# A change to a kernel

A Trainium2 kernel in Tile. Each change is traced through the code before it is run; then its result is given, and at the end why.

## The inputs

From the reference program:

~~~python
D_MODEL = 1024
BATCH = 1
SEQ = 2048
DEPTH = 1
EPS = 1e-6
N_HEADS_ATT = 8
N_KV_HEADS = 2
HEAD_DIM_ATT = 64
GROUP_SIZE = N_HEADS_ATT // N_KV_HEADS
WINDOW = 128
BLOCK = 128
N_HEADS_M = 4
HEAD_DIM_M = 128
CHUNK = 128
CONV_WIDTH = 3
ATT_Q = N_HEADS_ATT * HEAD_DIM_ATT
ATT_KV = N_KV_HEADS * HEAD_DIM_ATT
M_W = N_HEADS_M * HEAD_DIM_M
MIX_WIDTH = ATT_Q + M_W
N_GATES = 4 * N_HEADS_M
IN_SIZES = [ATT_Q, ATT_KV, ATT_KV, M_W, M_W, M_W, M_W, N_GATES]
IN_COLS = int(sum(IN_SIZES))
IN_SPLITS = [int(s) for s in np.cumsum(IN_SIZES)[:-1]]
D_FF = ((8 * D_MODEL // 3 + 255) // 256) * 256
N_MOD = 6
kernel_name = "hymba_style_attn_mlstm_encoder_layer"
_drawn_inputs = setup_inputs
def setup_inputs(seed: int = 0) -> dict:
    key = jax.random.key(seed)
    ks = jax.random.split(key, 20)
    nrm = lambda k, shape, scale: jax.random.normal(k, shape, jnp.float32) * scale
    gain = lambda k, shape: 1.0 + 0.02 * jax.random.normal(k, shape, jnp.float32)
    fb = jnp.linspace(3.0, 6.0, N_HEADS_M, dtype=jnp.float32)
    b_gates = jnp.concatenate([
        nrm(ks[8], (DEPTH, N_HEADS_M), 0.1),
        fb + nrm(ks[9], (DEPTH, N_HEADS_M), 0.1),
        nrm(ks[10], (DEPTH, N_HEADS_M), 0.1),
        fb + nrm(ks[11], (DEPTH, N_HEADS_M), 0.1),
    ], axis=-1)
    return {
        "x": nrm(ks[0], (BATCH, SEQ, D_MODEL), 1.0),
        "c": nrm(ks[1], (BATCH, D_MODEL), 1.0),
        "w_mod": nrm(ks[2], (DEPTH, D_MODEL, N_MOD * D_MODEL), D_MODEL ** -0.5),
        "b_mod": nrm(ks[3], (DEPTH, N_MOD * D_MODEL), 0.02),
        "g_norm1": gain(ks[4], (DEPTH, D_MODEL)),
        "w_in": nrm(ks[5], (DEPTH, D_MODEL, IN_COLS), D_MODEL ** -0.5),
        "conv_w": nrm(ks[6], (DEPTH, CONV_WIDTH, 2 * M_W), CONV_WIDTH ** -0.5),
        "conv_b": nrm(ks[7], (DEPTH, 2 * M_W), 0.02),
        "b_gates": b_gates,
        "sink": nrm(ks[12], (DEPTH, N_HEADS_ATT), 0.5),
        "g_attn_out": gain(ks[13], (DEPTH, ATT_Q)),
        "g_mlstm_out": gain(ks[14], (DEPTH, M_W)),
        "w_out": nrm(ks[15], (DEPTH, MIX_WIDTH, D_MODEL), MIX_WIDTH ** -0.5),
        "g_norm2": gain(ks[16], (DEPTH, D_MODEL)),
        "w_ffn_in": nrm(ks[17], (DEPTH, D_MODEL, 2 * D_FF), D_MODEL ** -0.5),
        "w_ffn_out": nrm(ks[18], (DEPTH, D_FF, D_MODEL), D_FF ** -0.5),
        "g_final": gain(ks[19], (D_MODEL,)),
    }
def setup_inputs(seed=0):
    import zlib
    import numpy as np
    out = dict(_drawn_inputs(seed))
    spreads = {}
    factors = {'g_norm1': 6.535,
     'conv_b': 200.0,
     'sink': 8.0,
     'g_attn_out': 63.798,
     'g_mlstm_out': 100.645,
     'g_norm2': 13.715,
     'g_final': 22.283}
    for name, (base, spread) in spreads.items():
        noise = np.random.default_rng([zlib.crc32(name.encode()), seed]).standard_normal(out[name].shape)
        drawn = base * np.exp(spread * noise) if base else spread * noise
        out[name] = __import__('jax').numpy.asarray(drawn.astype(out[name].dtype))
    for name, factor in factors.items():
        out[name] = (out[name] * factor).astype(out[name].dtype)
    return out
~~~

## The kernel

This version passes the check below. Parts that the changes do not touch are left out, as marked.

~~~python
import math
from collections import deque
from contextlib import ExitStack
from itertools import chain, islice
import concourse.bass as bass
import concourse.tile as tile
from concourse import mybir
from concourse.masks import make_identity
from concourse._compat import with_exitstack
F32 = mybir.dt.float32
F32R = mybir.dt.float32r
BF16 = mybir.dt.bfloat16
I32 = mybir.dt.int32
AF = mybir.ActivationFunctionType
ALU = mybir.AluOpType
MUL, ADD, SUB, MAX, MIN = ALU.mult, ALU.add, ALU.subtract, ALU.max, ALU.min
PSUM = bass.MemoryType.PSUM
DRAM = bass.MemoryType.DRAM
P = 128
T = 2048
D = 1024
KT = D // P
NT = T // P
NB = T // 512
DFF = 2816
HA, KV, HD = 8, 2, 64
HM = 4
EPS = 1e-6
NEG = -1e30
C_QA, C_KA, C_VA, C_QM, C_KM, C_VM, C_OM, C_G = 0, 512, 640, 768, 1280, 1792, 2304, 2816
# ... lines 31 to 35 left out
):
    nc = tc.nc
    pe, dve, act, pool, sp = nc.tensor, nc.vector, nc.scalar, nc.gpsimd, nc.sync
# ... lines 39 to 41 left out
    cp = ctx.enter_context(tc.tile_pool(name="const", bufs=1))
    dp = ctx.enter_context(tc.tile_pool(name="dram", bufs=1, space=DRAM))
    pp = ctx.enter_context(tc.tile_pool(name="psum", bufs=2, space=PSUM))
    def bank(tag, name):
        return pp.tile([P, 512], F32, tag=tag, name=name, bufs={"g": 2, "a": 2, "b": 1, "c": 2, "d": 1}[tag])
    def mm3(o, lh, ll, rh, rl, first, last):
        pe.matmul(o, lh, rh, start=first, stop=False)
        pe.matmul(o, lh, rl, start=False, stop=False)
        pe.matmul(o, ll, rh, start=False, stop=last)
    vst_d = dp.tile([T, KV, 2, HD], F32, name="vst_d")
    vaug_d = dp.tile([T, HM, 129], F32, name="vaug_d")
    qk_d = dp.tile([2, HM, NB, P, 512], F32, name="qk_d")
    qst_d = dp.tile([HA, P, T], F32, name="qst_d")
    kst_d = dp.tile([KV, 2, P, T], F32, name="kst_d")
    mxa_d = dp.tile([NT, 512, P], F32, name="mxa_d")
    mxm_d = dp.tile([HM, NT, P, P], F32, name="mxm_d")
    og_d = dp.tile([NT, HM, P, P], F32, name="og_d")
    x1_d = dp.tile([T, D], F32, name="x1_d")
    st_d = dp.tile([2, P], F32, name="st_d")
    rw_d = dp.tile([3, P], F32, name="rw_d")
    bc_d = dp.tile([HM, NT, 4, P], F32, name="bc_d")
    gate_d = dp.tile([2, D], F32, name="gate_d")
    hop_d = dp.tile([2, 7, 4, P, 512], F32, name="hop_d")
    a_d = dp.tile([7, DFF // P // 2, P, 2, 512], F32, name="a_d")
    ident = cp.tile([P, P], F32, name="ident")
    make_identity(nc, ident)
    ones_r = cp.tile([P, P], F32R, name="ones_r")
    dve.memset(ones_r.bitcast(F32), 1.0)
    ones = ones_r.bitcast(F32)
    cols = cp.tile([P, 112], F32, name="cols")
    sc_col = cp.tile([P, KT], F32, name="sc_col")
    mod = cp.tile([P, 6, KT], F32, name="mod")
    gs1 = cp.tile([P, KT], F32, name="gs1")
    gs2 = cp.tile([P, KT], F32, name="gs2")
    cvw = cp.tile([P, 3, KT], F32, name="cvw")
    cvb = cp.tile([P, KT], F32, name="cvb")
    gml = cp.tile([P, HM], F32, name="gml")
    O_C, O_G1, O_G2, O_CB, O_CW, O_BM, O_GA, O_GM = 0, 8, 16, 24, 32, 56, 104, 108
    def rsqrt(pl, v, n, d, tag, bufs=2):
        vv, hh, yi, a = (pl.tile([P, n], dt, tag=tag + i, name=tag + i, bufs=bufs)
                         for i, dt in (("v", F32), ("h", F32), ("y", I32), ("a", F32)))
        y = yi.bitcast(F32)
        dve.tensor_scalar(vv, v, 1.0 / d, EPS, MUL, ADD)
        dve.tensor_scalar(yi, vv.bitcast(I32), -0.5, 1597463007.0, MUL, ADD)
        dve.tensor_scalar(hh, vv, -0.5, None, MUL)
        for _ in range(3):
            dve.tensor_tensor(a, y, y, MUL)
            dve.tensor_tensor(a, a, hh, MUL)
            dve.scalar_tensor_tensor(y, a, 1.5, y, ADD, MUL)
        return y
    fill = deque()
    def pull(n=1):
        while n > 0 and fill:
            if next(fill[0], None) is None:
                fill.popleft()
            else:
                n -= 1
    def finish_fill(g):
        while any(f is g for f in fill):
            pull()
    def split(src, hi, lo):
        act.activation(hi, src, AF.Copy)
        dve.tensor_tensor(lo, src, hi.bitcast(F32), SUB)
    xs, s2s = ExitStack(), ExitStack()
    hp = ctx.enter_context(tc.tile_pool(name="big", bufs=1, side="left"))
    def big(i, name, shape=(P, 2, 512), dt=F32R):
        return hp.tile(list(shape), dt, tag=f"big{i}", name=name)
    class Kt:
        def __init__(self, n, name):
            self.t = [[big(8 * n + 4 * z + i, name) for i in range(4)] for z in range(2)]
        def __call__(self, z, k, sl=slice(None)):
            return self.t[z][k // 2][:, k % 2, sl]
    hT = []
    def normalised(pl, xt, on_act=False):
        ssq = pl.tile([P, 4], F32, tag="ssq", name="ssq")
        for i in range(4):
            jk = pl.tile([P, D], BF16, tag="junk", name="junk", bufs=1)
            act.activation(jk, xt[i], AF.Square, accum_out=ssq[:, i:i + 1])
        r = rsqrt(pl, ssq, 4, D, "rs")
        for i in range(4):
            if on_act:
                act.activation(xt[i], xt[i], AF.Copy, scale=r[:, i:i + 1])
            else:
                dve.tensor_scalar(xt[i], xt[i], r[:, i:i + 1], None, MUL)
    def turned(t, xt, k, tag, gs, shift):
        ps = bank(tag, "trn")
        for i in range(4):
            pe.transpose(ps[:, i * P:(i + 1) * P], xt[i][:, k * P:(k + 1) * P], ident)
        act.activation(t, ps, AF.Identity, bias=shift[:, k:k + 1], scale=gs[:, k:k + 1])
    def norm_block(pl, xt, gs, shift, dst):
        normalised(pl, xt)
        for k in range(KT):
            t = pl.tile([P, 512], F32, tag="ntmp", name="ntmp", bufs=2)
            turned(t, xt, k, "bd"[k % 2], gs, shift)
            dve.tensor_copy(dst(0, k), t)
            dve.tensor_tensor(dst(1, k), t, dst(0, k).bitcast(F32), SUB)
            yield True
    wm_slots = deque(range(8, 16))
    def load_mod(m, z):
        r = []
        for k in range(0, KT, 2):
            w = big(wm_slots[0], "wmod", (P, 2, 512), F32)
            wm_slots.rotate(-1)
            sp.dma_start(w, w_mod[k * P:(k + 2) * P, m * D + z * 512:m * D + (z + 1) * 512]
                         .rearrange("(k p) c -> p k c", p=P))
            r.append(w)
        return r
    def mod_sum(pl, m, z, ws_, n_pe):
        acc = pl.tile([P, 512], F32, tag="macc", name="macc")
        for k in range(n_pe, KT):
            w = ws_[k // 2][:, k % 2, :]
            if k == n_pe:
                dve.tensor_scalar(acc, w, sc_col[:, k:k + 1], None, MUL)
            else:
                dve.scalar_tensor_tensor(acc, w, sc_col[:, k:k + 1], acc, MUL, ADD)
        if n_pe:
            ps = bank("b", "modrow")
            for k in range(n_pe):
                pe.matmul(ps[:1, :], sc_col[:, k:k + 1], ws_[k // 2][:, k % 2, :], start=k == 0, stop=False)
            pe.matmul(ps[:1, :], ones[:, 0:1], acc, start=False, stop=True)
            row = pl.tile([1, 512], F32, tag="mrow", name="mrow", bufs=1)
            act.activation(row, ps[:1, :], AF.Copy)
            ps = bank("b", "modps")
            for k in range(4):
                pe.matmul(ps[:, k:k + 1], row[:, k * P:(k + 1) * P], ones[:1, 0:1], start=True, stop=True)
        else:
            ps = bank("d", "modps")
            for k in range(4):
                pe.matmul(ps[:, k:k + 1], acc[:, k * P:(k + 1) * P], ones[:, 0:1], start=True, stop=True)
        mod_bias(m, z, ps)
    def mod_bias(m, z, ps):
        o = O_BM + m * KT + 4 * z
        dve.tensor_tensor(mod[:, m, 4 * z:4 * z + 4], ps[:, :4], cols[:, o:o + 4], ADD)
    wslots = deque()
    def load_w(src, shape, gate=None):
        pl, i = wslots[0]
        wslots.rotate(-1)
        r = pl.tile([P, D], F32, tag="wraw", name="wraw", bufs=1)
        hi = pl.tile([P, D], F32R, tag=f"w{i}h", name="whi", bufs=1)
        lo = pl.tile([P, D], F32R, tag=f"w{i}l", name="wlo", bufs=1)
# ... lines 182 to 188 left out
    def proj_cols(c0):
        return load_w(w_in[:, c0:c0 + P].rearrange("(k p) c -> p k c", p=P), (KT, P))
    maskb = cp.tile([P, 2, P], F32, name="maskb")
    s1 = xs.enter_context(tc.tile_pool(name="sx", bufs=2, side="left", reuse_waits="tile"))
    with tc.tile_pool(name="sw", bufs=2, side="right", reuse_waits="tile") as sw:
        c8 = s1.tile([8, P], F32, name="c8", bufs=1)
        rows = s1.tile([112, P], F32, name="rows", bufs=1)
        sp.dma_start(c8, c.rearrange("o (a b) -> (o a) b", b=P))
        wm = {(1, 0): load_mod(1, 0)}
# ... lines 198 to 202 left out
        cc8 = s1.tile([P, KT], F32, name="cc8", bufs=1)
        th = s1.tile([P, KT], F32, name="th", bufs=1)
        dve.tensor_copy(cc8, ps[:, :KT])
        act.activation(th, cc8, AF.Tanh, scale=0.5)
        dve.scalar_tensor_tensor(sc_col, th, 1.0, cc8, ADD, MUL)
        dve.tensor_scalar(sc_col, sc_col, 0.5, None, MUL)
        ps = bank("a", "colps")
        pe.transpose(ps[:, :112], rows, ident[:112, :112])
# ... lines 211 to 215 left out
        pool.affine_select(maskb[:, 0, :], maskb[:, 0, :], pattern=[[1, P]], compare_op=ALU.is_ge,
                           fill=NEG, base=0, channel_multiplier=-1)
        pool.affine_select(maskb[:, 1, :], maskb[:, 1, :], pattern=[[-1, P]], compare_op=ALU.is_ge,
                           fill=NEG, base=0, channel_multiplier=1)
        bg = sw.tile([P, 16], F32, name="bg", bufs=1)
        sp.dma_start(bg, b_gates[0].partition_broadcast(P))
        def load_x(n):
            r = []
            for i in range(4):
                t = (big(20 + 4 * n + i, "xt", (P, D), F32) if n in (1, 2) else
                     s1.tile([P, D], F32, tag="x4", name="xt", bufs=4))
                sp.dma_start(t, x[(4 * n + i) * P:(4 * n + i + 1) * P, :])
                r.append(t)
            return r
        NA, NV = 272, 384
        wh = sw.tile([P, KT, NA + NV], F32R, name="wnh", bufs=1)
        wl = sw.tile([P, KT, NA + NV], F32R, name="wnl", bufs=1)
        BD = (slice(0, 4), slice(4, 8))
        def start_mod(z):
            for m in (1, 0):
                if (m, z) not in wm:
                    wm[m, z] = load_mod(m, z)
            for m, n_pe in ((1, 0), (0, 4)):
                mod_sum(s1, m, z, wm[m, z], n_pe)
            dve.scalar_tensor_tensor(gs1[:, BD[z]], mod[:, 1, BD[z]], 1.0, cols[:, O_G1 + 4 * z:O_G1 + 4 * z + 4], ADD, MUL)
        def load_nat(z):
            w4 = w_in[z * 512:(z + 1) * 512].rearrange("(k p) c -> p k c", p=P)
            r = [big(16 + 4 * z, "wnr", (P, 4, 144), F32)] + [big(17 + 4 * z + i, "wnr", (P, 2, 512), F32) for i in range(2)]
            sp.dma_start(r[0][:, :, 0:128], w4[:, :, C_VA:C_VA + 128])
            sp.dma_start(r[0][:, :, 128:144], w4[:, :, C_G:C_G + 16])
            for i in range(2):
                sp.dma_start(r[1 + i], w4[:, 2 * i:2 * i + 2, C_VM:C_VM + 512])
            return r
        def split_nat(z, r):
            ks = BD[z]
            act.activation(wh[:, ks, :144], r[0], AF.Copy)
            dve.tensor_tensor(wl[:, ks, :144], r[0], wh[:, ks, :144].bitcast(F32), SUB)
            for i in range(4):
                k, v = 4 * z + i, r[1 + i // 2][:, i % 2]
                act.activation(wh[:, k, 144:], v, AF.Copy)
                (pool, dve)[i % 2].tensor_tensor(wl[:, k, 144:], v, wh[:, k, 144:].bitcast(F32), SUB)
        def norm1(n, xt):
            hT.append(Kt(n, f"hT{n}"))
            return norm_block(s1, xt, gs1, mod[:, 0, :], hT[n])
        wrow = deque(["big24", "big25", "big26", "big27"])
        def mod_row(m):
            for z in range(2):
                acc = sw.tile([P, 512], F32, tag="macc", name="macc", bufs=1)
                for k in range(0, KT, 2):
                    w = (hp if "b" in wrow[0] else sw if "m" in wrow[0] else wp).tile([P, 2, 512], F32, tag=wrow[0], name="wmod", bufs=1)
# ... lines 266 to 268 left out
                    for i in range(2):
                        if k + i == 0:
                            dve.tensor_scalar(acc, w[:, 0, :], sc_col[:, 0:1], None, MUL)
                        else:
                            dve.scalar_tensor_tensor(acc, w[:, i, :], sc_col[:, k + i:k + i + 1], acc, MUL, ADD)
                hi = sw.tile([P, 512], F32R, tag="macch", name="macch", bufs=1)
                lo = sw.tile([P, 512], F32R, tag="maccl", name="maccl", bufs=1)
# ... lines 276 to 280 left out
                row = sw.tile([P, 512], F32, tag="macch", name="mrow", bufs=1)
# ... lines 282 to 288 left out
        def nat_mm(n, i, pa, pv, ks):
            for o, cs in ((pa[:, :NA], slice(0, NA)), (pv[:, :NV], slice(NA, NA + NV))):
                for k in ks:
                    lh, ll = (hT[n](s, k, slice(i * P, (i + 1) * P)) for s in (0, 1))
                    mm3(o, lh, ll, wh[:, k, cs], wl[:, k, cs], k == 0, k == KT - 1)
        gn = cp.tile([P, 2, 2, HM, NT], F32, name="gn")
# ... lines 295 to 308 left out
        for n in range(NB):
# ... lines 310 to 313 left out
            if n + 2 == NB:
# ... lines 315 to 317 left out
                wp = ctx.enter_context(tc.tile_pool(name="w", bufs=1, side="left", reuse_waits="tile"))
# ... lines 319 to 322 left out
            for i in range(4):
# ... lines 324 to 332 left out
                vs = sw.tile([P, KV, 2, HD], F32R, tag="vs", name="vs", bufs=1)
                va = sw.tile([P, HM, 129], F32, tag="va", name="va")
# ... lines 335 to 347 left out
    s2 = s2s.enter_context(tc.tile_pool(name="s2", bufs=2, side="right", reuse_waits="tile"))
    rT, wT, eT, dec = (s2.tile([P, P], F32, name=n, bufs=1) for n in ("rT", "wT", "eT", "dec"))
    def proj_mm(ps, w, n):
        for k in range(KT):
            for i in range(3):
                pe.matmul(ps, w[i == 2][:, k, :], hT[n](i == 1, k), start=(k == 0 and i == 0),
                          stop=(k == KT - 1 and i == 2))
                yield True
    def conv_tile(j, h, w=None):
# ... lines 357 to 359 left out
        edge = s2.tile([P, 2 * NB], F32, tag="edge", name="edge")
        prev = None
        def finish(a, n):
            t = s2.tile([P, 512], F32, tag="ctanh", name="ctanh")
            act.activation(t, a, AF.Tanh)
            dve.scalar_tensor_tensor(a, t, 1.0, a, ADD, MUL)
            sp.dma_start(qk_d[j, h, n], a)
        for n in range(NB):
            ps = bank("g", "gps")
            yield from proj_mm(ps, w, n)
            a = s2.tile([P, 512], F32, tag="cacc", name="cacc", bufs=3)
# ... lines 371 to 380 left out
    def qk_att(pl, tags, j):
        w = proj_cols(C_QA + j * P)
        for n in range(NB):
# ... lines 384 to 386 left out
            hi = pl.tile([P, 512], F32R, tag=tags[0][0], name="qhi", bufs=tags[0][1])
            lo = pl.tile([P, 512], F32R, tag=tags[1][0], name="qlo", bufs=tags[1][1])
# ... lines 389 to 400 left out
    def o_tiles(heads, blocks, ws_):
        if not ws_:
            ws_.extend(proj_cols(C_OM + h * P) for h in heads)
        for n in blocks:
            for h, w in zip(heads, ws_):
                ps = bank("g", "gps")
                yield from proj_mm(ps, w, n)
                t = wp.tile([P, 512], F32, tag="oth", name="oth")
                act.activation(t, ps, AF.Tanh, scale=0.5)
                sp.dma_start(og_d[4 * n:4 * n + 4, h].rearrange("c p t -> p c t"), t.rearrange("p (c t) -> p c t", c=4))
    later = []
    def tick():
        due = [f for k, f in later if k <= 0]
        later[:] = [[k - 1, f] for k, f in later if k > 0]
        for f in due:
            f()
    def mlstm(h, nb, nf):
        DS = float(128 ** -0.5)
        row = lambda d, cc: d * 64 + h * NT + cc
        cb = s2.tile([P, NT, 129], F32, tag="cb", name="cb", bufs=1)
        eTv = eT.rearrange("p (d r) -> p d r", d=2)
        def load_v(n):
            va = s2.tile([P, 4, 129], F32, tag="mv", name="mv", bufs=2)
            sp.dma_start(va, vaug_d[n * 512:(n + 1) * 512, h, :].rearrange("(c p) d -> p c d", p=P))
            return va
        def load_qk(j, n):
            t = s2.tile([P, 512], F32, tag="mqk", name="mqk", bufs=4)
            sp.dma_start(t, qk_d[j, h, n])
            return t
        def load_bc(cc):
            bc = s2.tile([P, 4, P], F32, tag="bc", name="bc", bufs=3)
            sp.dma_start(bc.rearrange("p j t -> p (j t)"), bc_d[h, cc].rearrange("j t -> (j t)").partition_broadcast(P))
            return bc
        def k_chunk(k_c, va_c, d, cc):
            tp = bank("a", "ktp")
            pe.transpose(tp[:, :P], k_c, ident)
            kn = s2.tile([P, P], F32, tag="kn", name="kn", bufs=3)
            act.activation(kn, tp[:, :P], AF.Copy)
            vw = s2.tile([P, 129], F32, tag="vw", name="vw", bufs=3)
            rr = row(d, cc)
            act.activation(vw, va_c, AF.Copy, scale=wT[:, rr:rr + 1])
            return kn, vw
        def kv_mm(kn, vw):
            kvp = bank("b", "kvp")
            pe.matmul(kvp[:, :129], kn, vw, start=True, stop=True)
            return kvp
# ... lines 447 to 471 left out
        def scores(cc):
# ... lines 473 to 480 left out
            ng = s2.tile([P, 2, P], F32, tag="ng", name="ng")
# ... lines 482 to 485 left out
            qs = s2.tile([P, 2, P], F32, tag="qs", name="qs")
# ... lines 487 to 489 left out
            sc = s2.tile([P, 2, P], F32, tag="sc", name="sc")
# ... lines 491 to 493 left out
        def products(cc, sc, qs, va_c, kv, cf):
            n, i = divmod(cc, 4)
            cn = None
            if kv:
                kvp = kv_mm(*kv)
                cn = s2.tile([P, 129], F32, tag="cf", name="cf")
# ... lines 500 to 512 left out
            if i == 0:
                out_[n] = (s2.tile([P, 4, P], F32, tag="hst", name="hst"), s2.tile([P, 4], F32, tag="mssq", name="mssq"))
            hst, ssq = out_[n]
            den = s2.tile([P, 2], F32, tag="den", name="den")
            rd = s2.tile([P, 2], F32, tag="rd", name="rd")
# ... lines 518 to 523 left out
            jk = s2.tile([P, P], BF16, tag="mjk", name="mjk", bufs=1)
# ... lines 525 to 530 left out
        def store(n, hst):
            tp = bank("a", "htp")
            for i in range(4):
                pe.transpose(tp[:, i * P:(i + 1) * P], hst[:, i, :], ident)
            og = s2.tile([P, 512], F32, tag="og", name="og", bufs=1)
            act.activation(og, tp, AF.Copy, scale=gml[:, h:h + 1])
            sp.dma_start(mxm_d[h, 4 * n:4 * n + 4].rearrange("c p t -> p c t"), og.rearrange("p (c t) -> p c t", c=4))
# ... lines 538 to 546 left out
    def att_loads(bi, kv):
        k0, k1 = max(0, bi - 1), min(NT - 1, bi + 1)
        nk = k1 - k0 + 1
        ks = slice(k0 * P, (k1 + 1) * P)
        q = s3.tile([P, 4, P], F32R, tag="aq", name="aq")
        sp.dma_start(q.bitcast(F32), qst_d[kv * 4:kv * 4 + 4, :, bi * P:(bi + 1) * P].rearrange("h p t -> p h t"))
        kk = s3.tile([P, 2, 3 * P], F32R, tag="ak", name="ak")
        sp.dma_start(kk[:, :, :nk * P].bitcast(F32), kst_d[kv, :, :, ks].rearrange("z p t -> p z t"))
        v = s3.tile([P, 3, P], F32R, tag="av", name="av", bufs=4)
        sp.dma_start(v[:, :nk, :].bitcast(F32), vst_d[ks, kv].rearrange("(n p) z d -> p n (z d)", p=P))
        return bi, kv, nk, (k0 - bi + 1) * P, q, kk, v
    class Unit:
        def __init__(self, bi, kv, nk, j0, q, kk, v):
            self.bi, self.kv, self.nk, self.j0, self.q, self.kk, self.v = bi, kv, nk, j0, q, kk, v
            self.NK = nk * P
            self.nmx = s3.tile([P, 4], F32, tag="nmx", name="nmx")
            self.rs = s3.tile([P, 4], F32, tag="ars", name="ars")
            self.p, self.pt = [], []
        def score(self, g):
            h, NK = self.kv * 4 + g, self.NK
            s = bank("a", "as")
            pe.matmul(s[:, :NK], self.q[:, g, :], self.kk[:, 0, :NK], start=True, stop=False)
            pe.matmul(s[:, :NK], self.q[:, g, :], self.kk[:, 1, :NK], start=False, stop=True)
            p = s3.tile([P, 3 * P], F32, tag="ap", name="ap", bufs=8)
            nm = self.nmx[:, g:g + 1]
            dve.tensor_tensor_reduce(out=p[:, :NK], in0=s[:, :NK], in1=bias[:, h, self.j0:self.j0 + NK], op0=ADD,
                                     op1=MIN, scale=-1.0, scalar=nsk[:, h:h + 1], accum_out=nm)
            act.activation(p[:, :NK], p[:, :NK], AF.Exp, bias=nm, scale=-1.0, accum_out=self.rs[:, g:g + 1])
            self.p.append(p)
        def normalize(self):
            dn = s3.tile([P, 4], F32, tag="adn", name="adn")
            dve.tensor_tensor(dn, self.nmx, skb[:, self.kv * 4:self.kv * 4 + 4], ADD)
            act.activation(dn, dn, AF.Exp)
            dve.tensor_tensor(dn, dn, self.rs, ADD)
            dve.reciprocal(dn, dn)
            for g in range(4):
                pool.tensor_scalar(self.p[g][:, :self.NK], self.p[g][:, :self.NK], dn[:, g:g + 1], 0.0, MUL, ADD)
        def transpose(self, i):
            if i >= self.nk:
                return
            tp = bank("ccb"[i], "atp")
            for g in range(4):
                pe.transpose(tp[:, g * P:(g + 1) * P], self.p[g][:, i * P:(i + 1) * P], ident)
            hi = s3.tile([P, 512], F32R, tag="apth", name="apth", bufs=3)
            lo = s3.tile([P, 512], F32R, tag="aptl", name="aptl", bufs=3)
            split(tp, hi, lo)
            self.pt.append((hi, lo))
        def values(self, i):
# ... lines 595 to 601 left out
            if i == self.nk - 1:
                t = s3.tile([64, 512], F32, tag="at", name="at")
# ... lines 604 to 611 left out
    t2 = s2.tile([P, 512], F32, tag="cacc", name="gt2", bufs=3)[:, :P]
    dve.memset(s2.tile([P, 512], F32, tag="ctanh", name="gt3")[:, 0:1], 0.0)
    gbig = s2.tile([P, NT, 129], F32, tag="cb", name="gates", bufs=1)
    free = iter(range(NT))
    def gt(name, w=1):
        t = gbig[:, next(free), :P]
        return t if w == 1 else t[:, :w]
# ... lines 619 to 644 left out
    sr = s2.tile([1, 2, P], F32, name="sr", bufs=1)
    sp.dma_start(sr, st_d.rearrange("(o j) r -> o j r", o=1))
    mn = s2.tile([1, P], F32, name="mn", bufs=1)
    rw = s2.tile([1, 3, P], F32, name="rw", bufs=1)
# ... lines 649 to 678 left out
    def gates_end():
        ps = bank("c", "gps2")
        for j, s in enumerate((r, wr, em)):
            pe.transpose(ps[:, j * P:(j + 1) * P], s, ident)
        for j, o in enumerate((rT, wT, eT)):
            dve.tensor_copy(o, ps[:, j * P:(j + 1) * P])
# ... lines 685 to 707 left out
    s3 = s3s.enter_context(tc.tile_pool(name="s3", bufs=2, side="right", reuse_waits="tile"))
    bias = s3.tile([P, HA, 3 * P], BF16, name="abias", bufs=1)
    skb = s3.tile([P, HA], F32, name="skb", bufs=1)
    nsk = s3.tile([P, HA], F32, name="nsk", bufs=1)
    sp.dma_start(skb, sink[0].partition_broadcast(P))
    dve.tensor_scalar(nsk, skb, -1.0, None, MUL)
    dd = s3.tile([P, 3 * P], F32, tag="ap", name="dd", bufs=8)
    d2 = s3.tile([P, 3 * P], F32, tag="ap", name="d2", bufs=8)
# ... lines 716 to 724 left out
    BO = tuple(reversed(range(NB)))
    TO = [4 * n + i for n in BO for i in range(4)]
    wo23 = []
    lasts = [o_tiles((2, 3), (n,), wo23) for n in BO]
    fill.extend([o_tiles((h,), range(NB), []) for h in (0, 1)] + lasts)
# ... lines 730 to 733 left out
    for s_ in range(len(order) + 2):
        if s_ + 1 == NT:
            for g in second:
                finish_fill(g)
        u0 = None
        if s_ < len(order):
            u0 = Unit(*ahead)
            if s_ + 1 < len(order):
                ahead = att_loads(*order[s_ + 1])
        for g in range(4):
            if u0:
                u0.score(g)
            pull(1)
            if u2 and g < 3:
                u2.values(g)
        if u0:
            u0.normalize()
        pull(1)
        for i in range(3):
            if u1:
                u1.transpose(i)
            pull(2 if i < 2 else 1)
        u2, u1 = u1, u0
    s3s.close()
    xp = ctx.enter_context(tc.tile_pool(name="xp", bufs=2, side="left", reuse_waits="tile"))
    mx = mxs.enter_context(tc.tile_pool(name="mx", bufs=2, side="right", reuse_waits="tile"))
    def mix_load(tt):
        raw = mx.tile([P, KT, P], F32, tag="mraw", name="mraw")
        sp.dma_start(raw[:, 0:4, :], mxa_d[tt].rearrange("(k p) t -> p k t", p=P))
        sp.dma_start(raw[:, 4:8, :], mxm_d[:, tt].rearrange("h p t -> p h t"))
        og = mx.tile([P, 4, P], F32, tag="og", name="og", bufs=1)
        sp.dma_start(og, og_d[tt].rearrange("h p t -> p h t"))
        xr = mx.tile([P, D], F32, tag="xr", name="xr")
        sp.dma_start(xr, x[tt * P:(tt + 1) * P, :])
        sq = mx.tile([P, 4, P], F32, tag="msq", name="msq", bufs=1)
        act.activation(sq, raw[:, 0:4, :], AF.Square)
        ss = mx.tile([P, P], F32, tag="mss", name="mss", bufs=1)
        dve.tensor_reduce(ss, sq.rearrange("p k t -> p t k"), axis=mybir.AxisListType.X, op=ADD)
        return tt, raw, og, xr, ss
    def mix_scale(tt, raw, og, xr, ss):
        ps = bank("b", "aps")
        pe.matmul(ps[:, :P], ones, ss, start=True, stop=True)
        r = rsqrt(mx, ps[:, :P], P, 512, "ar", 1)
        dve.scalar_tensor_tensor(raw[:, 4:8, :], og, 1.0, raw[:, 4:8, :], ADD, MUL)
        for k in range(4):
            dve.scalar_tensor_tensor(raw[:, k, :], raw[:, k, :], cols[:, O_GA + k:O_GA + k + 1], r, MUL, MUL)
        mh = mx.tile([P, KT, P], F32R, tag="mh", name="mh")
        ml = mx.tile([P, KT, P], F32R, tag="ml", name="ml")
        for ks in (slice(4, 8), slice(0, 4)):
            act.activation(mh[:, ks, :], raw[:, ks, :], AF.Copy)
        for e, ks in ((pool, slice(4, 8)), (dve, slice(0, 4))):
            e.tensor_tensor(ml[:, ks, :], raw[:, ks, :], mh[:, ks, :].bitcast(F32), SUB)
        return tt, xr, mh, ml
    wo = []
    def w_out_half(j):
        js = slice(j * 512, (j + 1) * 512)
        wo.append(Kt(3 - j, f"wo{j}"))
        for k in range(0, KT, 2):
            r = xp.tile([P, 2, 512], F32, tag="xt", name="wor", bufs=4)
            sp.dma_start(r, w_out[k * P:(k + 2) * P, js].rearrange("(k p) c -> p k c", p=P))
            hi, lo = (wo[j].t[z][k // 2] for z in range(2))
            pool.tensor_tensor(r, r, g1b[:, js].unsqueeze(1).to_broadcast([P, 2, 512]), MUL)
            act.activation(hi, r, AF.Copy)
            dve.tensor_tensor(lo, r, hi.bitcast(F32), SUB)
            pull(11)
    finish_fill(lasts[0])
    g1b = wp.tile([P, D], F32, tag="wraw", name="g1b", bufs=1)
    sp.dma_start(g1b, gate_d[0].partition_broadcast(P))
    mixes = deque([mix_load(TO[0])])
    pull(12)
    nxt = mix_scale(*mixes.popleft())
    mixes.append(mix_load(TO[1]))
    w_out_half(0)
    finish_fill(lasts[1])
    w_out_half(1)
    while fill:
        pull()
    OPS = ("B11", "B21", "T2", "T3", "T1", "T4", "B22")
    def norm2(hh, z, tags):
        n = BO[2 * hh + z]
        xt = [xp.tile([P, D], F32, tag="xt", name="x1t", bufs=4) for _ in range(4)]
        for i in range(4):
            sp.dma_start(xt[i], x1_d[(4 * n + i) * P:(4 * n + i + 1) * P, :])
        normalised(xp, xt, True)
        e = dve if hh else pool
        op = {o: hop_d[hh, i] for i, o in enumerate(OPS)}
        new = lambda: xp.tile([P, 512], F32, tag="n2", name="n2", bufs=5)
        for _ in range(4):
            yield True
        if z == 0:
            for k in range(KT):
                t = new()
                turned(t, xt, k, tags[k % 2], gs2, mod[:, 3, :])
                sp.dma_start(op["B11" if k < 4 else "B21"][k % 4], t)
                yield True
        else:
            for k in range(4):
                if hh == 0:
                    (b11, b21), (b12, b22) = ((w[:, 0, :], w[:, 1, :]) for w in (
                        wp.tile([P, 2, 512], F32, tag=f"w{i}{'hl'[k % 2]}", name="n2w", bufs=1) for i in range(2)))
                else:
                    b11, b21, b12, b22 = (new() for _ in range(4))
                t3 = new()
                sp.dma_start(b11, op["B11"][k])
                sp.dma_start(b21, op["B21"][k])
                turned(b12, xt, k, tags[0], gs2, mod[:, 3, :])
                yield True
                turned(b22, xt, k + 4, tags[1], gs2, mod[:, 3, :])
                sp.dma_start(op["B22"][k], b22)
                e.tensor_tensor(t3, b22, b12, SUB)
                sp.dma_start(op["T3"][k], t3)
                dve.tensor_tensor(b12, b12, b11, SUB)
                sp.dma_start(op["T1"][k], b12)
                dve.tensor_tensor(b11, b22, b12, SUB)
                sp.dma_start(op["T2"][k], b11)
                e.tensor_tensor(b21, b11, b21, SUB)
                sp.dma_start(op["T4"][k], b21)
                yield True
    def load_ops(hh, us):
        for u in us:
            hl = [[big(4 * u + 2 * z + i, OPS[u]) for i in range(2)] for z in range(2)]
            for i in range(2):
                hi, lo = hl[0][i], hl[1][i]
                sp.dma_start(lo.bitcast(F32), hop_d[hh, u, 2 * i:2 * i + 2].rearrange("k p t -> p k t"))
                act.activation(hi, lo.bitcast(F32), AF.Copy)
                (pool if hh and u in (3, 6) else dve).tensor_tensor(lo, lo.bitcast(F32), hi.bitcast(F32), SUB)
            yield hl
    def out_proj(tt, xr, mh, ml):
        for j in range(2):
            js = slice(j * 512, (j + 1) * 512)
            po = bank("ga"[j], "ops")
            for k in range(KT):
                mm3(po, mh[:, k, :], ml[:, k, :], wo[j](0, k), wo[j](1, k), k == 0, k == KT - 1)
                yield True
            dve.tensor_tensor(xr[:, js], xr[:, js], po, ADD)
        sp.dma_start(x1_d[tt * P:(tt + 1) * P, :], xr)
    ring = deque([("w", f"w{i}{z}") for i in range(2) for z in "hl"] + [("big", f"big{i}") for i in range(28, 32)]
                 + [("ff", f"r{i}") for i in range(4)])
    pools = {"w": wp, "big": hp}
    def ring_tile(name, shape=(P, 2, 512)):
        pl, tag = ring[0]
        ring.rotate(-1)
        return pools[pl].tile(list(shape), F32R, tag=tag, name=name, bufs=1)
    def load_raw(j, early=False):
        v = lambda t: t.rearrange("p (k c) -> p k c", c=P)
        g = wp.tile([P, D], F32, tag="wraw", name="graw", bufs=1)
        a21 = wp.tile([P, 512], F32, tag="oth", name="A21", bufs=1)
        a22 = (xp.tile([P, 512], F32, tag="junk", name="A22r", bufs=1) if early else
               pools["ff"].tile([P, 512], F32, tag="tm", name="A22r", bufs=1))
        cg, cu = (slice(o + j * P, o + (j + 1) * P) for o in (0, DFF))
        sp.dma_start(v(g), w_ffn_in[:, cg].rearrange("(k p) c -> p k c", p=P))
        sp.dma_start(v(a21), w_ffn_in[0:512, cu].rearrange("(k p) c -> p k c", p=P))
        sp.dma_start(v(a22), w_ffn_in[512:1024, cu].rearrange("(k p) c -> p k c", p=P))
        return g, a21, a22
    def weights(raw, early=False):
        w11, w12, s2_, s3_, s1_, w22, s4_ = (ring_tile(n) for n in ("A11", "A12", "S2", "S3", "S1", "A22", "S4"))
        g, a21, a22 = raw
        a11, a12 = g[:, :512], g[:, 512:]
        def part(t, f, e):
            act.activation(t[:, 0, :], f, AF.Copy)
            e.tensor_tensor(t[:, 1, :], f, t[:, 0, :].bitcast(F32), SUB)
        def comb(f, g, op):
            t = (xp.tile([P, 512], F32, tag="n2", name="sf", bufs=5) if early else
                 pools["ff"].tile([P, 512], F32, tag="sf", name="sf", bufs=2))
            pool.tensor_tensor(t, f, g, op)
            return t
# ... lines 900 to 913 left out
    for tt in range(NT):
        fill.append(out_proj(*nxt))
        if tt in (5, 9):
            norms.append(norm2(0, (tt - 5) // 4, "cd"))
        if tt == NT - 1:
            assert not norms
            hop.extend(load_ops(0, range(4)))
            nxt_w = weights(load_raw(0, True), True)
        for i in range(16):
            pull(1)
            if i == 0 and mixes:
                nxt = mix_scale(*mixes.popleft())
            if i == 2 and tt + 2 < NT:
                mixes.append(mix_load(TO[tt + 2]))
            if norms and i % 4 == 1 and next(norms[0], None) is None:
                norms.popleft()
        while fill:
            pull()
    hop.extend(load_ops(0, range(4, 7)))
    hand.close()
    mxs.close()
    with tc.tile_pool(name="ff", bufs=1, side="right", reuse_waits="tile") as ff:
        NJ = DFF // P
        KH = NJ // 2
        def ot(name, shape=(P, 512), dt=F32):
            return ff.tile(list(shape), dt, tag="ot", name=name, bufs=7)
        banks = deque("gaca")
        AOP = {o: i for i, o in enumerate(("A11", "A12", "S4", "A22", "S1", "S2", "S3"))}
        kept = {}
        def pair(hh, j, ws_, hop, after=lambda u: None):
            def prod(u):
                ps = bank(banks[0], "fp")
                banks.rotate(-1)
                w, (hi, lo) = ws_[u], hop[u]
                for k in range(4):
                    ks = slice(k * P, (k + 1) * P)
                    mm3(ps, w[:, 0, ks], w[:, 1, ks], hi[k // 2][:, k % 2, :], lo[k // 2][:, k % 2, :], k == 0, k == 3)
                return ps
            def store(o, t):
                sp.dma_start(a_d[AOP[o], j % KH, :, hh, :], t)
            half = j // KH
            s1_, g0, t0, u2, u3, up1 = (ot(n) for n in ("s1", "g0", "t0", "u2", "u3", "up1"))
            act.activation(s1_, prod(0), AF.Copy)
            dve.tensor_tensor(g0, prod(1), s1_, ADD)
# ... lines 958 to 968 left out
            if half == 0:
                kept[0], kept[1] = (ff.tile([P, 512], F32, tag=f"ka{i}", name=f"ka{i}", bufs=1) for i in range(2))
# ... lines 971 to 995 left out
        HOPS = {3: 1, 4: 1, 5: 1, 6: 4}
        JO = [m * KH + j for j in range(KH) for m in range(2)]
        raw = load_raw(JO[1])
# ... lines 999 to 1019 left out
        def from_ring(rg, name, shape):
            pl, tag = rg[0]
            rg.rotate(-1)
            return pools[pl].tile(list(shape), F32R, tag=tag, name=name, bufs=4 if tag == "xt" else 1)
        def load_a(u, k):
            ah, al = (from_ring(aring, n, (P, D)) for n in ("ah", "al"))
            sp.dma_start(al.bitcast(F32), a_d[AOP[u], k].rearrange("p h t -> p (h t)"))
            act.activation(ah, al.bitcast(F32), AF.Copy)
            dve.tensor_tensor(al, al.bitcast(F32), ah.bitcast(F32), SUB)
            return ah, al
        def split_w(f):
            w = from_ring(wring, "w2", (P, 2, 512))
            act.activation(w[:, 0, :], f, AF.Copy)
            dve.tensor_tensor(w[:, 1, :], f, w[:, 0, :].bitcast(F32), SUB)
            return w
        W2 = [{}, {}, {}]
        W11, W12, W22 = range(3)
        def load_w2(b, k):
            if b < 2:
                if k < 2:
                    t = xp.tile([P, 512], F32, tag="n2", name="w2n", bufs=5)
# ... lines 1041 to 1044 left out
            elif k == NJ // 2 - 1:
                t = wp.tile([P, 512], F32, tag="oth", name="w2o", bufs=1)
# ... lines 1047 to 1054 left out
        def load_w21(k):
            sp.dma_start(W2[1][k], w_ffn_out[(k + KH) * P:(k + KH + 1) * P, 0:512])
# ... lines 1057 to 1078 left out
        def operands(u, k):
            if u == "A11":
                load_w2(W11, k)
            if u == "S2":
                load_w2(W22, k)
            a = load_a(u, k)
            w = op_w(u, k)
            if u == "A11" :
                load_w2(W12, k)
            return a, w
        early = [operands("A11", k) for k in range(2)]
        pair(1, JO[-1], nxt_w, hop)
        g2h = wp.tile([P, D], F32, tag="wraw", name="g2h", bufs=1)
        sp.dma_start(g2h, gate_d[1].partition_broadcast(P))
        pool.tensor_scalar(g2h, g2h, 0.5, None, MUL)
        deps = xp.tile([P, 1], F32, name="deps", bufs=1)
        dve.memset(deps, D * EPS)
        gfb = [ff.tile([P, 512], F32, tag="sf", name="gfb", bufs=2) for _ in range(2)]
        for m in range(2):
            sp.dma_start(gfb[m], g_final[m * 512:(m + 1) * 512].partition_broadcast(P))
        M = (slice(0, 512), slice(512, 1024))
        ra, rb = [], []
        def x1_row(tt, slot):
            t = big(slot, "x1r", (P, D), F32)
            sp.dma_start(t, x1_d[tt * P:(tt + 1) * P, :])
            return t
        def root(v0, v1):
            vv, hh, yi, a = (xp.tile([P, 1], dt, tag="fr" + i, name="fr" + i, bufs=2)
                             for i, dt in (("v", F32), ("h", F32), ("y", I32), ("a", F32)))
            y = yi.bitcast(F32)
            dve.tensor_scalar(vv, v1, v0, 1.0 / D, ADD, MUL)
            dve.tensor_scalar(yi, vv.bitcast(I32), -0.5, 1597463007.0, MUL, ADD)
            dve.tensor_scalar(hh, vv, -0.5, None, MUL)
            for _ in range(3):
                dve.scalar_tensor_tensor(a, y, hh[:, 0:1], y, MUL, MUL)
                dve.scalar_tensor_tensor(y, a, 1.5, y, ADD, MUL)
            return y
        def square(z, m, o):
            jk = xp.tile([P, D], BF16, tag="junk", name="junk", bufs=1)
            act.activation(jk[:, M[m]], z[:, M[m]], AF.Square, accum_out=o)
        def row1(i):
# ... lines 1120 to 1124 left out
            ssq = xp.tile([P, 2], F32, tag="fssq", name="fssq")
            jk = xp.tile([P, D], BF16, tag="junk", name="junk", bufs=1)
# ... lines 1127 to 1131 left out
        sq0 = [xp.tile([P, 2], F32, tag="fssq0", name="fssq0", bufs=8) for _ in range(8)]
        def row0(i):
            xr = x1_row(TO[8 * (i // 4) + i % 4], i % 2)
            z = ra[i]
            pool.tensor_tensor(z, z, g2h, MUL)
            dve.tensor_tensor(z, z, xr, ADD)
        def row0_half(i, m, ps):
            z = ra[i][:, M[m]]
            dve.tensor_tensor(z, z, ps, ADD)
            square(ra[i], m, sq0[i][:, m:m + 1])
# ... lines 1142 to 1168 left out
        for u in ("A11", "S2", "S3", "S1", "A22", "A12", "S4"):
            KL = 7 if u == "S4" else 2
# ... lines 1171 to 1173 left out
            def mms(i, k, a, w):
                is_ = slice(i * P, (i + 1) * P)
                mm3(ps[i], a[0][:, is_], a[1][:, is_], w[:, 0, :], w[:, 1, :], k == 0, k == KH - 1)
# ... lines 1177 to 1192 left out
_INS = ['x', 'c', 'w_mod', 'b_mod', 'g_norm1', 'w_in', 'conv_w', 'conv_b', 'b_gates', 'sink',
        'g_attn_out', 'g_mlstm_out', 'w_out', 'g_norm2', 'w_ffn_in', 'w_ffn_out', 'g_final']
_OUTS = [((1, 2048, 1024), 'float32')]
def kernel(**inputs):
# ... lines 1197 to 1203 left out
    for name in _INS:
        a = _np.ascontiguousarray(inputs[name])
        arrays[f"in_{name}_dram"] = a
        args.append(nc.dram_tensor(f"in_{name}_dram", a.shape, _mybir.dt.from_np(a.dtype), kind="ExternalInput").ap())
    for i, (shape, dtype) in enumerate(_OUTS):
        dt = _mybir.dt.from_np(_np.dtype(dtype))
        args.append(nc.dram_tensor(f"out_{i}_dram", shape, dt, kind="ExternalOutput").ap())
# ... lines 1211 to 1216 left out
~~~

## The check

Each version is built for the chip and then run in the instruction-level simulator with its race detector on. The run must end, and the outputs must be finite and agree with the reference within bounds. A version can fail by a data race, a semaphore race, a deadlock, NaN or inf, wrong values, a read of memory that it has not written, or a refusal by the build. The simulator fills memory that was never written with NaN and refuses most reads of bytes that still belong to an earlier tile. Tile gives a tile its slot at its first write; tiles of one tag take their slots in the order in which the code first writes them, while other ready work may be reordered; a deadlock over slots is found when the kernel is built.

## Change 1, to the kernel above

~~~diff
--- before.py
+++ after.py
@@ -129,7 +129,7 @@
             pe.transpose(ps[:, i * P:(i + 1) * P], xt[i][:, k * P:(k + 1) * P], ident)
         act.activation(t, ps, AF.Identity, bias=shift[:, k:k + 1], scale=gs[:, k:k + 1])
     def norm_block(pl, xt, gs, shift, dst):
-        normalised(pl, xt)
+        normalised(pl, xt, len(hT) == 1)
         for k in range(KT):
             t = pl.tile([P, 512], F32, tag="ntmp", name="ntmp", bufs=2)
             turned(t, xt, k, "bd"[k % 2], gs, shift)
@@ -146,14 +146,14 @@
                          .rearrange("(k p) c -> p k c", p=P))
             r.append(w)
         return r
-    def mod_sum(pl, m, z, ws_, n_pe):
+    def mod_sum(pl, m, z, ws_, n_pe, e):
         acc = pl.tile([P, 512], F32, tag="macc", name="macc")
         for k in range(n_pe, KT):
             w = ws_[k // 2][:, k % 2, :]
             if k == n_pe:
-                dve.tensor_scalar(acc, w, sc_col[:, k:k + 1], None, MUL)
+                e.tensor_scalar(acc, w, sc_col[:, k:k + 1], None, MUL)
             else:
-                dve.scalar_tensor_tensor(acc, w, sc_col[:, k:k + 1], acc, MUL, ADD)
+                e.scalar_tensor_tensor(acc, w, sc_col[:, k:k + 1], acc, MUL, ADD)
         if n_pe:
             ps = bank("b", "modrow")
             for k in range(n_pe):
@@ -235,8 +235,8 @@
             for m in (1, 0):
                 if (m, z) not in wm:
                     wm[m, z] = load_mod(m, z)
-            for m, n_pe in ((1, 0), (0, 4)):
-                mod_sum(s1, m, z, wm[m, z], n_pe)
+            for m, n_pe in ((1, 0), (0, 0)):
+                mod_sum(s1, m, z, wm[m, z], n_pe, pool if (z, m) == (1, 0) else dve)
             dve.scalar_tensor_tensor(gs1[:, BD[z]], mod[:, 1, BD[z]], 1.0, cols[:, O_G1 + 4 * z:O_G1 + 4 * z + 4], ADD, MUL)
         def load_nat(z):
             w4 = w_in[z * 512:(z + 1) * 512].rearrange("(k p) c -> p k c", p=P)
~~~

### Trace

1. The diff, in order.
 - `norm_block`: `normalised(pl, xt, len(hT) == 1)`. This sets `on_act`, which picks ACT or DVE for scaling the four `xt` tiles by `r`.
 - `mod_sum`: a new parameter `e` does the writes of `acc` (tag `macc`, [128, 512] F32, SBUF), reading `w` (wmod tiles, big8 to big15) and `sc_col`.
 - `start_mod`: m=0 goes from `n_pe` 4 to 0, so `modrow`, `mrow` and bank "b" drop out and bank "d" is used. `e` is `pool` for (z, m) = (1, 0), else `dve`.

2. When is `len(hT) == 1` evaluated? `norm1` does `hT.append(Kt(...))` and then returns `norm_block(...)`, a generator whose body runs at its first `next`. The driver lines are left out, so the block that sees length 1 is not known for certain. The values do not depend on it: one branch is `act.activation(xt[i], xt[i], AF.Copy, scale=r[:, i:i + 1])`, the other a DVE multiply by the same column. Both give xt·r in fp32.

3. Is the ACT form legal here? `r` is `yi.bitcast(F32)`, a [128, 4] view, and the slice is [128, 1] in SBUF. Scale may be a per-partition pointer operand. `norm2` issues the same call on [128, 1024] F32 tiles. The output equals the input access for access, on an engine that streams one element at a time, so nothing is overwritten ahead of its read. The producer of `r` is DVE and the transposes that follow are on PE; these are tile accesses that Tile tracks, so both edges get semaphores.

4. Trips of `mod_sum` with `n_pe` = 0. k=0: `e.tensor_scalar(acc, w, sc_col[:, 0:1], None, MUL)` writes all 512 columns. k=4: `acc` = w·sc_col[:, 4] + acc from `ws_[2][:, 0, :]`. k=7 reads `ws_[3][:, 1, :]`. All eight rows of weights are covered, and `ws_` has four tiles of two. For m=0 the former version took k=0..3 on PE and 4..7 in `acc`; the sum is the same up to fp32 rounding.

5. The reduction over partitions. The `else` branch gives `ps[:, k:k+1] = acc[:, k*128:(k+1)*128].T @ ones[:, 0:1]` for k=0..3: K=128, M=128, N=1. Entry p of column k is column 128k+p of the modulation row, the layout the removed path produced from `row`. `start=True` on each clears the bank's bits, not the data; no column is accumulated a second time, so the four columns survive. `mod_bias` reads only `ps[:, :4]`, all written, and adds `cols[:, 56 + 4z : 60 + 4z]` for m=0.

6. Could bank "d" with one buffer close a cycle? Order of first writes in `start_mod`: m=1 fills d, `mod_bias` on DVE reads it, then m=0 fills d. The second fill needs only that DVE read, which needs nothing from m=0. `turned` also uses tag "d" for odd k, and is freed by its ACT read. If its shift is `mod[:, 0]`, that read may wait for m=0's result when a turned block is written earlier in code order than the z=1 modulation. For columns 4..7 the code must have produced `mod` by trace order, since Tile dependencies go back to earlier writes; so the reader never waits on a later one. No cycle.

7. `macc` in `s1` has two slots. For z=0 m=1 takes one and m=0 the other; z=1 reuses them after the PE reads. The `wmod` slots rotate 8-11, 12-15, 8-11, 12-15; the reload of 12-15 waits for DVE reads in z=0, and later owners of the slots wait for Pool's reads. Every release is upstream. Removing `mrow` (1 buffer, 2 KiB) only shrinks `s1`.

8. Pool order. Each Pool instruction reads `acc` written by the one before. Core k owns partitions 16k to 16k+15, and input, output and scalar all lie in the same partitions, so no core reads another's output. Pool touches no PSUM: `acc`, `w`, `sc_col` are SBUF, and the PSUM add in `mod_bias` stays on `dve`.

9. Does Pool accept these operations? `tensor_scalar` with a pointer scalar is used in `normalize` and with `None` as second operand for `g2h`. `scalar_tensor_tensor` on Pool is used nowhere in the printed lines, and the Trainium skill does not say whether the build takes it; it lists only `tensor_tensor` explicitly for elementwise adds there. The operands are plain: fp32, 512 contiguous columns, one pointer scalar, MUL and ADD. This stays the open risk of a refusal.

10. Weighing. Values, layout, banks and slots hold on the printed lines. The riskiest new access is Pool's in-place accumulation of `acc`, then read by PE; it is closed by `pe.matmul(ps[:, k:k + 1], acc[:, ...], ones[:, 0:1], start=True, stop=True)` reading the same tracked tile. What remains is the builder refusing `scalar_tensor_tensor` on Pool, not supported by any printed line. The forecast is a pass, with refusal the main alternative.

Verdict before the run: it passes the check (chance of passing: 73 in 100).

### Result

The version was refused by the build.

~~~text
ValueError: I-403: Engine Pool is invalid for TensorScalarPtr instruction. Must be DVE. A scalar_tensor_tensor runs only on the Vector engine (DVE), and the compiler refuses the program. Use nc.vector.scalar_tensor_tensor
  line 1212, in kernel: hybrid_layer_kernel(tc, *args)
  line 305, in hybrid_layer_kernel: start_mod(1)
  line 239, in start_mod: mod_sum(s1, m, z, wm[m, z], n_pe, pool if (z, m) == (1, 0) else dve)
  line 156, in mod_sum: e.scalar_tensor_tensor(acc, w, sc_col[:, k:k + 1], acc, MUL, ADD)
~~~

## Trying a fix

Step 9 named this risk. At kernel line 156, called from `start_mod(1)`, `e` is `pool`, and the message allows `scalar_tensor_tensor` only on DVE. Pool needs a multiply and a separate add; scaling the loaded `w` in place needs no extra tile.

~~~diff
--- before.py
+++ after.py
@@ -153,6 +153,9 @@
             if k == n_pe:
                 e.tensor_scalar(acc, w, sc_col[:, k:k + 1], None, MUL)
+            elif e is dve:
+                e.scalar_tensor_tensor(acc, w, sc_col[:, k:k + 1], acc, MUL, ADD)
             else:
-                e.scalar_tensor_tensor(acc, w, sc_col[:, k:k + 1], acc, MUL, ADD)
+                e.tensor_scalar(w, w, sc_col[:, k:k + 1], None, MUL)
+                e.tensor_tensor(acc, acc, w, ADD)
         if n_pe:
             ps = bank("b", "modrow")
~~~

The traceback shows that Pool's `tensor_scalar` at k=0 was issued without a refusal, and Pool's `tensor_tensor` appears elsewhere. Each weight row is scaled once, and no printed line reads it afterwards; all operands are in SBUF on the same partitions. Space is unchanged. The remaining risks are a later build check, or a slot or ordering fault in left-out lines that the refusal hid. These look small, so a pass is expected. Chance of passing: 88 in 100.

The patched version passed the check.

The run confirms the cure in the simulator (the patched version was not run on a chip): Pool keeps the sum for (z, m) = (1, 0). From k=1 on, one fused instruction becomes two, and all three parts of the change stay. The raw weights of those rows are overwritten in `w`, which no printed line reads again. No other printed `scalar_tensor_tensor` goes through an engine variable.

## Why change 1 failed

The rule that decides the case comes from the builder's message: this operation exists for the Vector engine alone, so shape, dtype and memory of the operands play no part. Before the change the same accumulation was protected by a fixed `dve`. The Pool instruction that precedes it, the `tensor_scalar` at k=0, raised nothing. The patched version also keeps `n_pe` = 0 for m=0, so the move off the PE path was not the cause.

On a chip. The build refuses this version, so no program exists and nothing reaches a chip.

The trace in hindsight. Step 9 reached the deciding place and asked the right question, but left it open. Step 10 then called a refusal "not supported by any printed line" and forecast a pass. Plain operands were treated as reassurance, though the question was whether Pool has the operation at all.

The printed code pointed the other way. Pool is given `tensor_scalar`, `tensor_tensor` and `affine_select`, while every other printed `scalar_tensor_tensor` is on `dve`. `mix_scale` shows the contrast: its `e.tensor_tensor` is shared between `pool` and `dve`, yet its `scalar_tensor_tensor` calls are all on `dve`. That pattern is a hint and not proof; the refusal itself needs the builder's rule. A chance of 73 was too high with this open.

Step 5's columns 56+4z to 60+4z and step 7's slot rotation recount correctly. The patched version keeps the `on_act` line, `n_pe` = 0 for m=0 and the bank "d" branch, and its pass agrees with the conclusions of steps 3 to 7 on values, banks and slots.

To carry over. When a change moves DVE work to another engine, by name or through an engine parameter, check separately that the new engine has each method called on it: `tensor_scalar` and `tensor_tensor` were built for Pool in this kernel, but `scalar_tensor_tensor` is DVE-only by the builder's message.
